# A change to a kernel

A Trainium2 kernel in raw Bass. Each change is traced through the code before it is run; then its result is given, and at the end why.

## The inputs

From the reference program:

~~~python
D_MODEL = 1024
BATCH = 1
SEQ = 512
DEPTH = 2
NORM_EPS = 1e-6
D_FF = 2816
D_MIX = D_MODEL
MLA_HEADS = 8
MLA_NOPE_DIM = 64
MLA_ROPE_DIM = 32
MLA_V_DIM = 64
MLA_QK_DIM = MLA_NOPE_DIM + MLA_ROPE_DIM
MLA_Q_RANK = 256
MLA_KV_RANK = 128
MLA_WIDTH = MLA_HEADS * MLA_V_DIM
ROPE_THETA = 10000.0
Q_BLOCK = 128
CONV_WIDTH = D_MIX // 4
CONV_KERNEL = 31
HY_WIDTH = D_MIX - MLA_WIDTH - CONV_WIDTH
HY_ORDER = 2
HY_SHORT_KERNEL = 3
HY_EMB_DIM = 33
HY_FILTER_DIM = 64
HY_FAST_DECAY_PCT = 0.3
HY_SLOW_DECAY_PCT = 1.5
HY_DECAY_TARGET = 1e-2
HY_FILTER_OUT = HY_ORDER * 2 * HY_WIDTH
IN_MLA_Q = MLA_Q_RANK
IN_MLA_KV = MLA_KV_RANK
IN_MLA_KPE = MLA_ROPE_DIM
IN_CONV = 2 * CONV_WIDTH
IN_HY = (HY_ORDER + 1) * HY_WIDTH
OFF_Q = 0
OFF_KV = OFF_Q + IN_MLA_Q
OFF_KPE = OFF_KV + IN_MLA_KV
OFF_CONV = OFF_KPE + IN_MLA_KPE
OFF_HY = OFF_CONV + IN_CONV
IN_COLS = OFF_HY + IN_HY
DEPTH_2 = 1
MEM_LEN = 256
HEAD_DIM = 64
NSA_HEADS = 16
NSA_KV_GROUPS = 4
CMP_LEN = 32
CMP_STRIDE = 16
def setup_inputs(seed=0):
    out = dict(first_inputs(seed))
    for name, value in second_inputs(seed + 1).items():
        if name != "x":
            out[name + "_2"] = value
    return out
def setup_inputs(seed=0):
    import zlib
    import numpy as np
    out = dict(_drawn_inputs(seed))
    spreads = {}
    factors = {'conv_ln_b': 2.895,
     'hy_filt_freq': 5.54,
     'g_mix_2': 3.128,
     'cmp_pos_k_2': 64.0,
     'cmp_pos_v_2': 64.0,
     'b_rg_a_2': 33.855,
     'b_rg_i_2': 8.0,
     'g_mem_2': 8.0,
     'g_mlp_2': 10.204,
     'g_final_2': 8.065,
     'conv_b_2': 3.632}
    for name, (base, spread) in spreads.items():
        noise = np.random.default_rng([zlib.crc32(name.encode()), seed]).standard_normal(out[name].shape)
        drawn = base * np.exp(spread * noise) if base else spread * noise
        out[name] = __import__('jax').numpy.asarray(drawn.astype(out[name].dtype))
    for name, factor in factors.items():
        out[name] = (out[name] * factor).astype(out[name].dtype)
    return out
~~~

## The kernel

This version passes the check below. Parts that the changes do not touch are left out, as marked.

~~~python
import itertools
import math
from contextlib import ExitStack
import numpy as np
import concourse.bass as bass
from concourse import mybir
F32 = mybir.dt.float32
F32R = mybir.dt.float32r
I32 = mybir.dt.int32
ALU = mybir.AluOpType
ACT = mybir.ActivationFunctionType
AX = mybir.AxisListType
P = 128
T = 512
TB = T // P
D = 1024
KC = D // P
F = 2816
PARTS = (12, 10)
DEPTH = 2
# ... lines 21 to 31 left out
HD = 64
NCMP = (T - 32) // 16 + 1
CPAD = 32
# ... lines 35 to 56 left out
def column_places():
    at, places = 0, {}
    for layer in range(DEPTH):
# ... lines 60 to 63 left out
        places[name] = at
        at += n
    return places, at
def stream():
# ... lines 68 to 72 left out
    def ffn(parts, per):
        for part in parts:
            add(8, per * part)
            add(part, 8)
# ... lines 77 to 100 left out
    before = FIRST[s - 1] if s else 0
# ... lines 102 to 104 left out
class Walk:
# ... lines 106 to 108 left out
    def gemm(self):
        self.n += 1
        self.m += 1
        return self.n - 1, self.m - 1
# ... lines 113 to 116 left out
    def bank(self):
        self.m += 1
        return self.m - 1
def at_turn(base, per, i):
    return base if i is None else i * per + base
def build(nc, d):
    places, ncols = column_places()
    plan, _ = stream()
    ctx = ExitStack()
    with ctx:
# ... lines 127 to 129 left out
        K1 = 1024
        KB2 = T * 4
        X_AT, U_AT, RING_AT = 0, 16 * K1, 48 * K1
        H_AT = 96 * K1
        TMP_AT = 144 * K1
        ROPE_AT = 166 * K1
        SMALL_AT = 170 * K1
        x = place("x", [P, KC, T], F32, X_AT)
        u_hi = place("u_hi", [P, KC, T], F32R, U_AT)
        u_lo = place("u_lo", [P, KC, T], F32R, U_AT + 16 * K1)
# ... lines 140 to 144 left out
        sq = [place(f"sq{i}", [P, T], F32, TMP_AT + i * KB2) for i in range(2)]
        std = place("std", [P, T], F32, TMP_AT + 2 * KB2)
        rinv = place("rinv", [P, T], F32, TMP_AT + 3 * KB2)
        full = [place(f"full{i}", [P, T], F32, TMP_AT + (4 + i) * KB2) for i in range(3)]
# ... lines 149 to 152 left out
        cols = place("cols", [P, ncols], F32, SMALL_AT)
        at = SMALL_AT + (ncols * 4 + 31) // 32 * 32
        ident = place("ident", [P, P], F32, at)
        ones = place("ones", [P, P], F32, at + 512)
        rot = place("rot", [P, P], F32, at + 1024)
        mx, nb, sums, e0, ri = (place(name, [P, 8, 8], F32, at + 1536 + 256 * k)
# ... lines 159 to 163 left out
        R_AT = 175 * K1
        def mid(name, shape, at, dt=F32):
            return place(name, shape, dt, at)
# ... lines 167 to 207 left out
        w_qn = mid("w_qn", [P, 2, HEADS * NOPE], R_AT + 8 * K1)
        w_qr = mid("w_qr", [P, 2, HEADS * ROPE], R_AT + 12 * K1)
        w_kvb = mid("w_kvb", [P, 2, T], TMP_AT + 7 * KB2)
        w_extra = [[mid(f"w_extra_{part}{j}", [P, KC * P], R_AT + (16 + 8 * j + 4 * e) * K1, F32R)
                    for e, part in enumerate(("hi", "lo"))] for j in range(2)]
        pt = [mid(f"pt{i}", [P, 1, TB, P], R_AT + 2 * i * K1) for i in range(4)]
        y2 = mid("y2", [P, KC, T], R_AT)
        gm0 = mid("gm0", [P, 2, T], R_AT + 16 * K1)
        w_ra = mid("w_ra", [P, 2, KC, P], H_AT)
        xc = [mid(f"xc{i}", [P, T], H_AT + (8 + 2 * i) * K1) for i in range(2)]
        kx = mid("kx", [P, 2, MEM], H_AT + 12 * K1)
# ... lines 219 to 225 stand in the diff
        mem_lo = mid("mem_lo", [P, KC, MEM], H_AT + 37 * K1, F32R)
        qx = mid("qx", [P, 2, T], R_AT + 16 * K1)
        ox = mid("ox", [P, 2, T], R_AT + 28 * K1)
        w_xo = mid("w_xo", [P, 2, D], R_AT + 20 * K1)
        gm2 = sg[1]
        prob_x = [mid(f"prob_x{i}", [P, MEM], TMP_AT + 4 * KB2 + i * MEM * 4) for i in range(6)]
        ptx = [mid(f"ptx{i}", [P, 4, P], H_AT + (40 + 2 * i) * K1) for i in range(2)]
        q2 = mid("q2", [P, KC, T], H_AT)
        k2 = mid("k2", [P, 2, GROUPS, T], H_AT + 16 * K1)
        v2 = mid("v2", [P, 2, TB, 2, P], H_AT + 32 * K1)
        w_c1 = place("w_c1", [P, 8, SLOT], F32, RING_AT)[:, :, KC * P:SLOT].rearrange("p s (c n) -> p s c n", n=256)
        c_dup = mid("c_dup", [P, GROUPS, T], H_AT + 4 * K1)
# ... lines 238 to 254 left out
        ring = banks[0:4]
# ... lines 256 to 271 left out
        taken = [sem(f"taken{i}") for i in range(4)]
        sq_ready = sem("sq_ready")
        sq_used = sem("sq_used")
        sum_done = sem("sum_done")
        rinv_ready = sem("rinv_ready")
        gate_ready = sem("gate_ready")
        hid_full = sem("hid_full")
        u_full = sem("u_full")
# ... lines 280 to 284 left out
        vec_ready = sem("vec_ready")
        act_ready = sem("act_ready")
# ... lines 287 to 346 left out
        def col(name, layer, k, rows=P):
            c = places[(name, layer) if layer is not None else name] + k
            return cols[0:rows, c:c + 1]
# ... lines 350 to 353 left out
        def wait_taken(eng, m, i=None):
            eng.wait_ge(taken[m % 4], at_turn(m // 4 + 1, 1, i))
# ... lines 356 to 401 left out
        TURN, VALUES = 3, 4
# ... lines 403 to 432 left out
        def _(pool):
            n = layer = 0
            for k, first, count in plan:
                def split(j, i=None, dst=None, back=SPLIT):
# ... lines 437 to 440 left out
                    if i is not None:
                        pool.sem_inc(pool_tick, 1)
                    if i is not None or m >= SPLIT:
                        pool.wait_ge(gemm_done, at_turn(m - back + 1, RING, i))
                        if i is not None:
                            pool.sem_inc(pool_tick, 1)
# ... lines 447 to 449 left out
                    for q in range(PIECES):
                        part = slice(q * size, q * size + size)
                        ins = pool.tensor_tensor(lo[:, part], raw[:, part], hi[:, part].bitcast(F32), ALU.subtract)
                    ins.then_inc(w_split, 1)
                if (k, count) == (8, 8) and layer < DEPTH:
                    for j in range(2):
                        split(j)
                    pool.wait_ge(vec_ready, 3 + 15 * layer + 6)
# ... lines 458 to 473 left out
        def _(pe):
            w = Walk()
            def open_bank(m, i=None):
                if i is not None or m >= 4:
                    pe.wait_ge(taken[m % 4], at_turn(m // 4, 1, i))
                return ring[m % 4]
# ... lines 480 to 495 left out
            def norm(tiles, size=T, split=True, m=None):
                m = w.bank() if m is None else m
                out = open_bank(m)
                for c in range(tiles):
                    pe.wait_ge(sq_ready, w.sq + 1)
                    pe.matmul(out[:, 0:size], ones[:, :], sq[w.sq % 2][:, 0:size], start=(c == 0),
                              stop=(c == tiles - 1)).then_inc(sq_used, 1)
                    w.sq += 1
                w.full += tiles
                w.norm += 1
                if split:
                    w.split += tiles
            def norm_x(split=True):
                m = w.bank()
                w.sq += KC
                w.full += KC
                w.norm += 1
                if split:
                    w.split += KC
                square_sums(m)
            def square_sums(m):
# ... lines 517 to 522 stand in the diff
                    if j == 0 and behind_first is not None:
                        behind_first()
                with pe.Fori(1, count // 4) as i:
                    for j in range(4):
                        body(j, i)
                w.n += count
                w.m += count
            def ffn(parts, per, steps=None, layer=0):
                at = 0
                m_sums = w.bank()
                w.sq += KC
                w.full += KC
                w.norm += 1
                w.split += KC
                for p, part in enumerate(parts):
                    behind = (lambda: square_sums(m_sums)) if p == 0 else None
                    def up(j, i):
                        ready = u_arrives if i is None and j == 0 and p == 0 else None
                        multiply(w.n + j, open_bank(w.m + j, i)[:, :], KC, lambda c: u_hi[:, c, :],
                                 lambda c: u_lo[:, c, :], i, ready)
                    for count in steps[p] if steps else (per * part,):
                        looped(count, up, behind)
                        behind = None
                        if steps:
                            filter_products(layer, at)
                            at += 1
                    def down(j, i):
                        ready = (lambda c: pe.wait_ge(h_ready, w.hid + c + 1)) if i is None and j == 0 else None
                        multiply(w.n + j, open_bank(w.m + j, i)[:, :], part, lambda c: h_hi[:, c, :],
                                 lambda c: h_lo[:, c, :], i, ready)
                    looped(8, down)
                    w.hid += part
                    if steps and p == 0:
                        filter_products(layer, at)
                        at += 1
# ... lines 558 to 589 left out
            def attention(units, beside_slot):
                u0, p0 = w.unit, w.part
                for m in range(w.m - 4, w.m):
                    wait_taken(pe, m)
                for s in range(len(units) + VALUES):
# ... lines 595 to 614 left out
                    if s >= VALUES and (s - VALUES) % 2 == 1:
                        both = [(units[s - VALUES - 1 + e], u0 + s - VALUES - 1 + e) for e in range(2)]
# ... lines 617 to 635 left out
            def pairs(units):
                u0, p0 = w.unit, w.part
                steps = len(units) // 2
# ... lines 639 to 647 left out
                for s in range(steps + 2):
# ... lines 649 to 672 left out
                    def project(gap, gaps):
                        nonlocal at
                        end = FIRST[s] + CHUNKS[s] * (gap + 1) // gaps if s < steps else at
                        for g in range(at, end):
# ... lines 677 to 682 left out
                            bank = beside[b % 2]
# ... lines 684 to 762 left out
            def mixer(layer):
# ... lines 764 to 829 left out
                outs = [open_bank(m) for a, m in at["back", 0]]
# ... lines 831 to 877 left out
                def beside_slot(s):
# ... lines 879 to 885 left out
                    elif s == 7:
                        pe.wait_ge(act_ready, w.act + 6)
                    elif s == 12:
                        pe.wait_ge(vec_ready, v0 + 8)
                        sums_of_squares(banks[3])
                    elif s == 15:
                        pe.wait_ge(vec_ready, v0 + 11)
# ... lines 893 to 898 left out
                    elif s == 26:
                        pe.wait_ge(vec_ready, v0 + 13)
# ... lines 901 to 908 left out
                pe.wait_ge(vec_ready, v0 + 7)
# ... lines 910 to 949 left out
            pe.wait_ge(consts_in, 16 * 3)
            pe.wait_ge(vec_ready, 1)
            w.vec += 1
            w.loads += 2
            for layer in range(DEPTH):
                ffn(PARTS, 2, STEPS1, layer)
                if layer == 0:
                    w.vec += 2
# ... lines 958 to 968 stand in the diff
                if t == 0:
                    pe.wait_ge(small_in, 16 * w.loads)
                wait_taken(pe, w.m - 3)
                for k in range(2):
                    a, m = w.small()
                    pe.matmul(open_bank(m)[:, :], w_ra[:, k, t, :], xc[t % 2][:, :], start=True,
                              stop=True).then_inc(aux_done, 1)
                if t == 4:
                    pe.wait_ge(mem_squared, 1)
                    a, m = w.small()
                    out = open_bank(m)
# ... lines 980 to 1004 left out
            def cross(k):
                if k < 8:
                    hp, i = divmod(k, TB)
                    if k == 0:
                        for m in range(kx_ready - 5, kx_ready + 1):
                            wait_taken(pe, m)
                        pe.wait_ge(vec_ready, w.vec)
# ... lines 1012 to 1122 left out
        def _(act):
            w = Walk()
            def done(n, i=None):
                act.wait_ge(gemm_done, at_turn(n + 1, 4, i))
            def take(dst, src, m, func=ACT.Copy, **kw):
                return act.activation(dst, src, func, **kw).then_inc(taken[m % 4], 1)
# ... lines 1129 to 1131 left out
            def to_high(dst):
                act.wait_ge(u_full, w.full + 1)
                act.activation(dst, full[w.split % 3][:, 0:dst.shape[-1]], ACT.Copy).then_inc(u_hi_ready, 1)
                w.full += 1
                w.split += 1
            def norm(srcs, dim, ready, highs=None, size=T, between=None, m=None):
                for c, s in enumerate(srcs):
                    ready(c)
                    if w.sq >= 2:
                        act.wait_ge(sq_used, w.sq - 1)
                    act.activation(sq[w.sq % 2][:, 0:size], s, ACT.Square).then_inc(sq_ready, 1)
                    w.sq += 1
                if between is not None:
                    between()
                m = w.bank() if m is None else m
                act.wait_ge(sq_used, w.sq)
                if w.norm:
                    act.wait_ge(rinv_ready, w.norm)
                take(std[:, 0:size], ring[m % 4][:, 0:size], m, ACT.Sqrt, scale=1.0 / dim, bias=col("eps", None, 0))
                w.norm += 1
                if highs is None:
                    w.full += len(srcs)
                else:
                    for dst in highs:
                        to_high(dst)
            def norm_x(ready, scaled_later=False, split=True, over_operands=False):
                for c in range(KC):
                    ready(c)
                    if w.sq >= 2:
                        act.wait_ge(sq_used, w.sq - 1)
                    act.activation(sq[w.sq % 2][:, :], x[:, c, :], ACT.Square).then_inc(sq_ready, 1)
                    w.sq += 1
                    if scaled_later and not over_operands:
                        to_high(u_hi[:, c, :])
                if over_operands:
                    for c in range(KC):
                        to_high(u_hi[:, c, :])
                m = w.bank()
                w.sums += 1
                act.wait_ge(sum_done, w.sums)
                if w.norm:
                    act.wait_ge(rinv_ready, w.norm)
                take(std[:, :], ring[m % 4][:, :], m, ACT.Sqrt, scale=1.0 / D, bias=col("eps", None, 0))
                w.norm += 1
                if not split:
                    w.full += KC
                elif not scaled_later:
                    for c in range(KC):
                        to_high(u_hi[:, c, :])
            def high_tiles(a=0, b=KC):
                return [u_hi[:, c, :] for c in range(a, b)]
            def x_updated(c):
                wait_taken(act, w.m - KC + c)
# ... lines 1185 to 1188 left out
            def ffn(parts, per, steps=None, layer=0):
                at = 0
                for p, part in enumerate(parts):
                    first = 0
                    def chunk(i, c):
                        if per == 2:
                            wait_taken(act, w.m + 2 * c, i)
                            act.activation(sg[c % 2][:, :], full[c % 2][:, :], ACT.Silu).then_inc(gate_ready, 1)
                        else:
                            m = w.m + c
                            done(w.n + c, i)
                            act.activation(sg[c % 2][:, :], ring[m % 4][:, :], ACT.Relu)\
                               .then_inc(act_ready, 1)
                        act.wait_ge(hid_full, at_turn(w.hid + c + 1, 4 // per, i))
                        act.sem_inc(act_tick, 1)
                        dst = h_hi[:, first + c, :] if i is None else \
                            h_hi[:, bass.ds(i * (4 // per) + first + c, 1), :].rearrange("p o t -> p (o t)")
                        act.activation(dst, htmp[c % 2][:, :], ACT.Copy).then_inc(h_hi_ready, 1)
                    def turn(i):
                        for c in range(4 // per):
                            chunk(i, c)
                    for count in steps[p] if steps else (per * part,):
                        looped(count, 4, turn)
                        w.n += count
                        w.m += count
                        w.hid += count // per
                        first += count // per
                        if steps:
                            filter_sines(layer, at)
                            at += 1
                    if per == 1:
                        w.act += part
                    w.n += 8
                    w.m += 8
                    if steps and p == 0:
                        filter_sines(layer, at)
                        at += 1
# ... lines 1226 to 1270 left out
            def attention(units, beside_slot):
                u0, p0 = w.unit, w.part
                for s in range(len(units) + TURN):
# ... lines 1274 to 1284 left out
                    if s < len(units):
# ... lines 1286 to 1291 left out
                        act.activation(keep[:, 0:n], sc[:, 0, 0:n], ACT.Exp, bias=nb[:, j, 0:1],
                                       scale=u["scale"], accum_out=sums[:, j, 0:1]).then_inc(exp_done, 1)
# ... lines 1294 to 1297 left out
            def pairs(units):
                u0, p0, i0 = w.unit, w.part, w.item
                steps = len(units) // 2
                marks, m_out = {}, None
                turns = turns_before = 0
                for s in range(steps + 2):
# ... lines 1304 to 1333 left out
                    for e in range(2):
# ... lines 1335 to 1343 left out
                        if s < steps:
# ... lines 1345 to 1351 left out
                            for b in range(2):
                                act.activation(keep[b][:, 0:n_], sc[:, b, 0:n_], ACT.Exp, bias=nb[:, j, b:b + 1],
                                               scale=u["scale"], accum_out=sums[:, j, b:b + 1])\
# ... lines 1355 to 1361 left out
            def mixer(layer):
# ... lines 1363 to 1378 left out
                def square(src):
# ... lines 1380 to 1435 left out
                def deviation(src, used, dim):
                    act.wait_ge(sq_used, used)
                    act.wait_ge(rinv_ready, w.norm)
                    act.activation(std[:, :], src, ACT.Sqrt, scale=1.0 / dim, bias=col("eps", None, 0)).then_inc(root_in, 1)
                    w.norm += 1
                def high(c, src, full_at):
                    act.wait_ge(u_full, full_at)
                    act.activation(u_hi[:, c, :], src, ACT.Copy).then_inc(u_hi_ready, 1)
# ... lines 1444 to 1447 left out
                def beside_slot(s):
                    if s < 6:
                        h = s + 2
                        act.wait_ge(rope_put, 3 * layer + 3)
                        act.activation(q_all[NOPE:QK, h, :], htmp[h // 4][ROPE * (h % 4):ROPE * (h % 4) + ROPE, :],
                                       ACT.Copy).then_inc(act_ready, 1)
                    elif s in (8, 10):
                        act.wait_ge(vec_ready, v0 + 8 + (s - 8) // 2)
# ... lines 1456 to 1458 left out
                    elif s in (17, 18):
                        act.wait_ge(vec_ready, v0 + 12 + s - 17)
# ... lines 1461 to 1468 left out
                    elif s in (27, 28):
                        act.wait_ge(vec_ready, v0 + 14 + s - 27)
                        act.activation(y_conv[:, s - 27, :], y_conv[:, s - 27, :], ACT.Silu,
                                       bias=col("ln_b", layer, s - 27)).then_inc(act_ready, 1)
                    elif s == 29:
                        for t in range(2):
                            act.wait_ge(act_ready, w.act + 7 + t)
# ... lines 1476 to 1496 left out
            load_filter(0)
            act.wait_ge(consts_in, 16 * 3)
            w.vec += 1
            for layer in range(DEPTH):
                if layer:
                    load_filter(layer)
                norm_x((lambda c: None) if layer == 0 else x_updated, scaled_later=True)
                ffn(PARTS, 2, STEPS1, layer)
# ... lines 1505 to 1520 stand in the diff
                w.gemm()
                n, m = w.gemm()
                done(n)
                if t >= 2:
                    act.wait_ge(vec_ready, v0 + t - 1)
                take(gg[t % 2][:, :], ring[m % 4][:, :], m, ACT.Gelu_apprx_tanh)
                n, m = w.gemm()
                done(n)
                if t >= 1:
                    act.wait_ge(vec_ready, v0 + t)
                take(gm1[:, :], ring[m % 4][:, :], m, ACT.Sigmoid)
                for k, (dst, b) in enumerate(((rs, "b_a"), (isg, "b_i"))):
# ... lines 1533 to 1538 left out
                act.activation(th[:, :], rs[:, :], ACT.Tanh, scale=lamt[:, 7, t:t + 1]).then_inc(act_ready, 1)
                act.wait_ge(act_ready, w.act + 1)
                act.activation(sqt[:, :], th[:, :], ACT.Sqrt).then_inc(act_ready, 1)
# ... lines 1542 to 1549 left out
                elif t == 3:
                    act.wait_ge(mem_in, 16)
                    act.activation(mem_sq[:, :, :], mem_t[:, :, :], ACT.Square).then_inc(mem_squared, 1)
# ... lines 1553 to 1560 left out
            act.wait_ge(vec_ready, w.vec)
# ... lines 1562 to 1576 left out
            def cross(k):
# ... lines 1578 to 1584 left out
                if k < 8:
                    for e in range(2):
# ... lines 1587 to 1590 left out
                        act.activation(prob_x[x_ % 6][:, :], score_x[e][:, 0:MEM], ACT.Exp, bias=nb[:, x_ % 8, 0:1],
                                       scale=HD ** -0.5, accum_out=sums[:, x_ % 8, 0:1]).then_inc(x_exp, 1)
            for side in range(2):
                if side == 1:
                    act.wait_ge(vec_ready, w.vec)
# ... lines 1596 to 1630 left out
                else:
                    small_load(w_xo[:, :, :], d["w_xo"])
                    for e in range(2):
                        dst = v_cmp[CPAD * e:CPAD * e + NCMP, :, e, :]
# ... lines 1635 to 1674 left out
        def _(dve):
            w = Walk()
            links = [0]
            def step(ins):
                links[0] += 1
                ins.then_inc(dve_link, 1)
                return links[0]
            def link(ins):
                dve.wait_ge(dve_link, step(ins))
            def done(n, i=None):
                dve.wait_ge(gemm_done, at_turn(n + 1, 4, i))
# ... lines 1686 to 1690 left out
            def norm(srcs, gains, outs=None, lows=None, highs=None, size=T, signal=None, gathered=False, m=None,
                     root=None):
                if root is None:
                    m = w.bank() if m is None else m
                    if not gathered:
                        w.sq += len(srcs)
                    wait_taken(dve, m)
                else:
                    dve.wait_ge(root_in, root)
                if w.full:
                    dve.wait_ge(u_full, w.full)
                if w.hid:
                    dve.wait_ge(hid_full, w.hid)
                dve.reciprocal(rinv[:, 0:size], std[:, 0:size]).then_inc(rinv_ready, 1)
                w.norm += 1
                dve.wait_ge(rinv_ready, w.norm)
                count = len(srcs)
                for c in range(count + 1):
                    if c < count:
                        if outs is not None:
                            out = outs[c]
                        else:
                            out = full[(w.split + c) % 3][:, 0:size]
                            if w.split + c >= 3:
                                dve.wait_ge(u_ready, w.split + c - 2)
                        dve.scalar_tensor_tensor(out, srcs[c], gains(c), rinv[:, 0:size], ALU.mult,
                                                 ALU.mult).then_inc(signal or u_full, 1)
                    if c >= 1 and outs is None:
                        dve.wait_ge(u_hi_ready, w.split + c)
                        dve.tensor_tensor(lows[c - 1], full[(w.split + c - 1) % 3][:, 0:size],
                                          highs[c - 1].bitcast(F32), ALU.subtract).then_inc(u_ready, 1)
                w.full += count
                if outs is None:
                    w.split += count
            def x_tiles():
                return [x[:, c, :] for c in range(KC)]
            def norm_x(name, layer, gathered=True):
                norm(x_tiles(), lambda c: col(name, layer, c), lows=[u_lo[:, c, :] for c in range(KC)],
                     highs=[u_hi[:, c, :] for c in range(KC)], gathered=gathered)
            def pass_over_x(scale, gains=None, over_operands=False):
                def scaled(c):
# ... lines 1732 to 1735 left out
                    dve.tensor_scalar(full[(w.split + c) % 3][:, :], x[:, c, :], gains(c), None,
                                      ALU.mult).then_inc(u_full, 1)
                def low(c):
                    dve.wait_ge(u_hi_ready, w.split + c + 1)
                    dve.tensor_tensor(u_lo[:, c, :], full[(w.split + c) % 3][:, :],
                                      u_hi[:, c, :].bitcast(F32), ALU.subtract).then_inc(u_ready, 1)
                at_once = gains is not None and not over_operands
                for c in range(KC + 1):
                    if c < KC:
                        tile = x[:, c, :]
                        if scale is not None:
                            n, m = w.gemm()
                            done(n)
                            dve.scalar_tensor_tensor(tile, ring[m % 4][:, :], scale, tile, ALU.mult,
                                                     ALU.add).then_inc(taken[m % 4], 1)
# ... lines 1751 to 1753 left out
                    if c:
                        dve.wait_ge(sq_ready, w.sq + 1)
                        square = sq[w.sq % 2][:, :]
                        if c == 1:
                            dve.tensor_copy(std[:, :], square).then_inc(sq_used, 1)
                        else:
                            dve.wait_ge(sq_used, w.sq)
                            dve.tensor_tensor(std[:, :], std[:, :], square, ALU.add).then_inc(sq_used, 1)
# ... lines 1762 to 1770 left out
                if gains is not None:
                    w.full += KC
                    w.split += KC
                    m = w.bank()
                    wait_taken(dve, m)
                    dve.wait_ge(u_full, w.full)
                    if w.hid:
                        dve.wait_ge(hid_full, w.hid)
# ... lines 1779 to 1784 stand in the diff
                    body(i)
            def add_to_x(scale):
                def turn(i):
                    for j in range(4):
                        m = w.m + j
                        tile = x[:, j, :] if i is None else \
                            x[:, bass.ds(i * 4 + j, 1), :].rearrange("p o t -> p (o t)")
                        done(w.n + j, i)
                        dve.scalar_tensor_tensor(tile, ring[m % 4][:, :], scale, tile, ALU.mult,
                                                 ALU.add).then_inc(taken[m % 4], 1)
# ... lines 1795 to 1801 stand in the diff
                    def chunk(i, c):
                        turn_size = 4 // per
                        hid = htmp[c % 2][:, :]
                        if per == 2:
                            gate, up = w.m + 2 * c, w.m + 2 * c + 1
                            done(w.n + 2 * c, i)
                            dve.tensor_tensor(full[c % 2][:, :], ring[gate % 4][:, :], rinv[:, :],
                                              ALU.mult).then_inc(taken[gate % 4], 1)
                            done(w.n + 2 * c + 1, i)
                            dve.tensor_tensor(hid, ring[up % 4][:, :], rinv[:, :],
                                              ALU.mult).then_inc(taken[up % 4], 1)
# ... lines 1813 to 1815 left out
                        else:
                            m = w.m + c
                            dve.wait_ge(act_ready, at_turn(w.act + c + 1, 4, i))
                            dve.tensor_tensor(full[c % 2][:, :], sg[c % 2][:, :], rinv[:, :],
                                              ALU.mult).then_inc(taken[m % 4], 1)
# ... lines 1821 to 1823 left out
                        dst = h_lo[:, first + c, :] if i is None else \
# ... lines 1825 to 1833 left out
                    for count in steps[p] if steps else (per * part,):
# ... lines 1835 to 1837 left out
                        w.hid += count // per
                        first += count // per
                        if per == 2:
                            w.gate += count // per
                        if steps:
                            filter_angles(layer, at)
                            at += 1
                    if per == 1:
                        w.act += part
                    scale = 0.5 if per == 2 else 1.0
                    if p < len(parts) - 1:
                        add_to_x(scale)
# ... lines 1850 to 1855 stand in the diff
                link(dve.tensor_scalar(n, a, 1.0 / (2.0 * math.pi), MAGIC, ALU.mult, ALU.add))
                link(dve.tensor_scalar(n, n, MAGIC, None, ALU.subtract))
                for part in TWO_PI:
                    link(dve.scalar_tensor_tensor(a, n, -part, a, ALU.mult, ALU.add))
            def clamp_angle(a):
                return dve.tensor_scalar(a, a, 3.1415925, -3.1415925, ALU.min, ALU.max)
            def filter_angles(layer, at):
                if at == 0 and layer == 0:
# ... lines 1864 to 1869 left out
                    dve.wait_ge(vec_ready, w.vec)
# ... lines 1871 to 1873 left out
                elif 1 <= at < 4:
# ... lines 1875 to 1878 left out
                    elif layer == 0:
                        dve.wait_ge(act_ready, w.act)
# ... lines 1881 to 1910 left out
            def rotate(raw, outs, cos, sin, rows, cols_, m_raw, temps=sq, mark=None):
# ... lines 1912 to 1919 left out
                dve.tensor_tensor(t2, ring[m % 4][0:rows, 0:cols_], sin, ALU.mult)\
                   .then_inc(taken[m % 4], 1)
                dve.wait_ge(dve_link, links[0])
                wait_taken(dve, m)
                for k, (out, r0) in enumerate(outs):
# ... lines 1925 to 1928 left out
                    ins = dve.tensor_tensor(out, a_, b_, ALU.add)
# ... lines 1930 to 1932 left out
            def attention(units, take_tile, beside_slot):
                u0, p0, i0 = w.unit, w.part, w.item
# ... lines 1935 to 1941 left out
                        dve.tensor_scalar(nb[:, j, 0:1], mx[:, j, 0:1], -u["scale"], None, ALU.mult)\
# ... lines 1943 to 1960 left out
            def pairs(units, take_tile):
                u0, p0, i0 = w.unit, w.part, w.item
                steps = len(units) // 2
# ... lines 1964 to 1993 left out
                        dve.scalar_tensor_tensor(nb[:, j, 0:2], mx[:, j, 0:2], -u["scale"],
                                                 floors[:, 2 * u["i"]:2 * u["i"] + 2], ALU.mult, ALU.min)\
# ... lines 1996 to 2042 left out
            def mixer(layer):
# ... lines 2044 to 2057 left out
                def convolve(count):
                    for t, tap in itertools.islice(taps, count):
# ... lines 2060 to 2063 left out
                        else:
                            ins = dve.scalar_tensor_tensor(acc, src, c("conv_w", TAPS * t + tap), acc,
# ... lines 2066 to 2106 left out
                def gated(o, ch):
# ... lines 2108 to 2118 left out
                    ins = dve.scalar_tensor_tensor(tmp, parity(hy[:, k, :]), weighed[:, k:k + 1],
# ... lines 2120 to 2127 left out
                def rope(i, raw, cos, sin, turned_, mark=None):
# ... lines 2129 to 2133 left out
                    ins = dve.tensor_tensor(t2, turned_, sin, ALU.mult)
# ... lines 2135 to 2191 left out
                def inverted(i, quarter):
                    part = slice(P * quarter, P * quarter + P)
                    if quarter == 0:
                        dve.wait_ge(root_in, 4 * layer + i)
                        dve.wait_ge(u_full, w.full)
                        dve.wait_ge(vec_ready, w.vec)
                    ins = dve.reciprocal(rinv[:, part], std[:, part])
                    if quarter == 3:
                        ins.then_inc(rinv_ready, 1)
# ... lines 2201 to 2206 left out
                def beside_slot(s):
# ... lines 2208 to 2220 left out
                    elif s in (19, 20):
                        dve.wait_ge(rinv_ready, w.norm)
                        scaled(hy[:, s - 15, :], c("g_out", s - 13)).then_inc(u_full, 1)
# ... lines 2224 to 2226 left out
                    elif s in (26, 27):
                        dve.wait_ge(rinv_ready, w.norm)
# ... lines 2229 to 2237 left out
                dve.wait_ge(rinv_ready, w.norm)
                dve.wait_ge(act_ready, w.act)
                for t in range(2):
                    scaled(y_conv[:, t, :], c("g_out", 4 + t)).then_inc(u_full, 1)
                w.full += 2
                for t in range(2):
                    low(4 + t, y_conv[:, t, :])
                norm([y_mla[:, k, :] for k in range(4)], lambda k: c("g_out", k),
                     lows=[u_lo[:, k, :] for k in range(4)], highs=[u_hi[:, k, :] for k in range(4)],
                     root=4 * layer + 4)
                pass_over_x(1.0, lambda k: col("g_ffn2", layer, k), over_operands=True)
            arrived(dve.memset(ones[:, :], 1.0))
            dve.wait_ge(consts_in, 16 * 3)
            w.loads += 2
            pass_over_x(None, lambda k: col("g_ffn1", 0, k))
# ... lines 2253 to 2280 stand in the diff
            def causal_conv(t):
                m = mark(t)
                dve.wait_ge(gemm_done, n0 + 3 * t + 1)
                src, acc = ring[m % 4], xc[t % 2]
                link(dve.tensor_scalar(acc[:, :], src[:, :], col("conv_w2", None, 4 * t + 3),
                                       col("conv_b2", None, t), ALU.mult, ALU.add))
                for k in (2, 1):
                    link(dve.scalar_tensor_tensor(acc[:, 3 - k:T], src[:, 0:T - 3 + k], col("conv_w2", None, 4 * t + k),
                                                  acc[:, 3 - k:T], ALU.mult, ALU.add))
                dve.scalar_tensor_tensor(acc[:, 3:T], src[:, 0:T - 3], col("conv_w2", None, 4 * t),
                                         acc[:, 3:T], ALU.mult, ALU.add).then_inc(taken[m % 4], 1)
            causal_conv(0)
            for t in range(KC):
# ... lines 2294 to 2300 left out
                dve.wait_ge(act_ready, w.act + 2)
# ... lines 2302 to 2312 left out
                if t == 4:
                    wait_taken(dve, mark(4) + 5)
                    link(dve.reciprocal(rinv[:, 0:MEM], std[:, 0:MEM]))
                if t in (4, 5):
                    for c in range(4 * (t - 4), 4 * (t - 4) + 4):
                        ins = dve.scalar_tensor_tensor(mem_t[:, c, :], mem_t[:, c, :], col("g_mem", None, c),
                                                       rinv[:, 0:MEM], ALU.mult, ALU.mult)
                    if t == 5:
                        ins.then_inc(mem_scaled, 1)
                if t == 6:
                    dve.wait_ge(mem_high, 1)
                    for c in (0, 4):
# ... lines 2325 to 2330 stand in the diff
            dve.wait_ge(small_in, 16 * w.loads)
            done(w.n - 1)
            step(dve.memset(k_cmp[:, :, :, :], 0.0))
            step(dve.memset(v_cmp[:, :, :, :], 0.0))
            step(dve.memset(floors[:, 0:8:2], 1e30))
            link(dve.tensor_scalar(floors[:, 1:8:2], cols[:, places["padfloor"]:places["padfloor"] + TB], -HD ** -0.5,
                                   None, ALU.mult))
            flat = GROUPS * NCMP
            def cross(k):
# ... lines 2340 to 2361 left out
            for side in range(2):
# ... lines 2363 to 2374 left out
                for k in range(2):
                    outs = [(k2[HD * half:HD * half + HD, side, 2 * k + par, :], HD * par)
# ... lines 2377 to 2468 left out
def layout(a):
    k = shape_constants()
    w = {8: [], 10: [], 12: []}
    def ffn(i, name):
        gate, up, down = (a[f"{name}_w_{x}"][i] for x in ("gate", "up", "down"))
        first = 0
        for part in PARTS:
            c = slice(P * first, P * (first + part))
            pair = np.stack([_blocks(gate[:, c], KC), _blocks(up[:, c], KC)], 1)
            w[8].append(pair.reshape(2 * part, P, D))
            w[part].append(_blocks(down[c], part))
            first += part
# ... lines 2481 to 2510 left out
    cols = []
# ... lines 2512 to 2564 left out
~~~

## The check

Each version is built for the chip and then run in the instruction-level simulator with its race detector on. The run must end, and the outputs must be finite and agree with the reference within bounds. A version can fail by a data race, a semaphore race, a deadlock, NaN or inf, wrong values, a read of memory that it has not written, or a refusal by the build. The simulator fills memory that was never written with NaN and refuses most reads of bytes that still belong to an earlier tile. The race detector takes semaphore waits and drains, with what follows from them, as order. Queue order serves between TensorE's matmuls and transposes, except in the row-tile case below; on another engine it does not order a compute instruction's write after an earlier compute instruction's read, whatever the distance. It also counts as data races, when nothing orders them, two engines on one PSUM bank and 32-partition quadrant, reads included; two matmuls from different row tiles of one tiling mode into one bank and quadrant; and two Pool instructions in which different Q7 cores both read or both write the same 16 partitions, the cores being counted from each operand's start partition. A wait on an engine's compute instruction covers its earlier compute instructions. Most reads of SBUF or PSUM bytes last written under another tensor's name are refused, padding included.

## Change 1, to the kernel above

~~~diff
--- before.py
+++ after.py
@@ -219,7 +219,8 @@
         vx = mid("vx", [P, 2, MEM], H_AT + 14 * K1)
         rs, sqt, gm1, rw, ra, rh = (mid(name, [P, T], H_AT + (16 + 2 * i) * K1)
                                     for i, name in enumerate(("rs", "sqt", "gm1", "rw", "ra", "rh")))
-        lamt = mid("lamt", [P, 8, KC], H_AT + 28 * K1)
+        both = mid("both", [P, T], R_AT + 28 * K1)
+        lamt = mid("lamt", [P, 10, KC], R_AT + 30 * K1)
         mem_t = mid("mem_t", [P, KC, MEM], R_AT + 20 * K1)
         mem_sq = mid("mem_sq", [P, KC, MEM], H_AT + 29 * K1)
         mem_hi = mid("mem_hi", [P, KC, MEM], H_AT + 29 * K1, F32R)
@@ -517,6 +518,19 @@
                 out = open_bank(m)
                 pe.wait_ge(sq_used, w.sq)
                 pe.matmul(out[:, :], ones[:, :], std[:, :], start=True, stop=True).then_inc(sum_done, 1)
+            def norm_twice():
+                both_m, first_m = w.bank(), w.bank()
+                q0 = w.sq
+                w.sq += 2 * KC
+                w.full += KC
+                w.norm += 2
+                w.split += KC
+                for e, (m, sums_) in enumerate(((both_m, std), (first_m, both))):
+                    out = open_bank(m)
+                    pe.wait_ge(sq_used, q0 + 2 * KC - 3 + e)
+                    pe.matmul(out[:, :], ones[:, :], sums_[:, :], start=True, stop=False)
+                    pe.wait_ge(sq_ready, q0 + 2 * KC - 1 + e)
+                    pe.matmul(out[:, :], ones[:, :], sq[(q0 + e) % 2][:, :], start=False, stop=True).then_inc(sum_done, 1)
             def looped(count, body, behind_first=None):
                 for j in range(4):
                     body(j, None)
@@ -958,11 +972,10 @@
                     w.act += 2
                 mixer(layer)
                 ffn(PARTS, 2)
-            norm_x(split=False)
-            norm(KC)
+            norm_twice()
             w.loads += 1
             w.vec += 1
-            w.act += 2
+            w.act += 5
             for t in range(KC):
                 for k in range(3):
                     of_u(u_arrives if t == 0 and k == 0 else None)
@@ -1505,16 +1518,35 @@
                 mixer(layer)
                 norm_x(x_updated, scaled_later=True, over_operands=True)
                 ffn(PARTS, 2)
-            norm_x(x_updated, split=False)
-            u0 = w.full
-            norm([x[:, c, :] for c in range(KC)], D, lambda c: act.wait_ge(u_full, u0 - KC + c + 1), high_tiles())
+            gain = cols[:, places["g_final1"]:places["g_final1"] + KC]
+            act.activation(lamt[:, 0, :], cols[:, places["lam"]:places["lam"] + KC], ACT.Abs)\
+               .then_inc(act_ready, 1)
+            act.activation(lamt[:, 6, :], gain, ACT.Square).then_inc(act_ready, 1)
+            act.activation(lamt[:, 9, 0:1], col("eps", None, 0), ACT.Square).then_inc(act_ready, 1)
+            act.wait_ge(act_ready, w.act + 3)
+            act.activation(lamt[:, 1, :], lamt[:, 0, :], ACT.Exp, scale=-1.0).then_inc(act_ready, 1)
+            act.activation(lamt[:, 6, :], lamt[:, 6, :], ACT.Sqrt, bias=col("eps", None, 0)).then_inc(act_ready, 1)
+            w.act += 5
+            act.wait_ge(act_ready, w.act)
+            for c in range(KC):
+                x_updated(c)
+                for e in range(2):
+                    act.wait_ge(sq_used, w.sq - 1)
+                    act.activation(sq[w.sq % 2][:, :], x[:, c, :], ACT.Square,
+                                   scale=1.0 if e else lamt[:, 6, c:c + 1]).then_inc(sq_ready, 1)
+                    w.sq += 1
+            for e, (root, bias) in enumerate(((std, lamt[:, 9, 0:1]), (both, col("eps", None, 0)))):
+                m = w.bank()
+                w.sums += 1
+                act.wait_ge(sum_done, w.sums)
+                if e == 0:
+                    act.wait_ge(rinv_ready, w.norm)
+                take(root[:, :], ring[m % 4][:, :], m, ACT.Sqrt, scale=1.0 / D, bias=bias)
+            w.norm += 2
+            for dst in high_tiles():
+                to_high(dst)
             small_load(w_ra[:, :, :, :], d["w_ra"])
             act.dma_start(mem_t[:, :, :], d["mem_t"]).then_inc(mem_in, 16)
-            act.activation(lamt[:, 0, :], cols[:, places["lam"]:places["lam"] + KC], ACT.Abs)\
-               .then_inc(act_ready, 1)
-            act.wait_ge(act_ready, w.act + 1)
-            act.activation(lamt[:, 1, :], lamt[:, 0, :], ACT.Exp, scale=-1.0).then_inc(act_ready, 1)
-            w.act += 2
             w.vec += 1
             v0 = w.vec
             for t in range(KC):
@@ -1779,6 +1811,48 @@
                     dve.reciprocal(rinv[:, :], std[:, :]).then_inc(rinv_ready, 1)
                     w.norm += 1
                     dve.wait_ge(rinv_ready, w.norm)
+            def lambda_rate():
+                w.act += 5
+                dve.wait_ge(act_ready, w.act)
+                lam = cols[:, places["lam"]:places["lam"] + KC]
+                e, s, t_, z, p = (lamt[:, k, :] for k in (1, 2, 3, 4, 5))
+                link(dve.tensor_scalar(t_, e, 2.0, None, ALU.add))
+                link(dve.reciprocal(t_, t_))
+                link(dve.tensor_tensor(s, e, t_, ALU.mult))
+                link(dve.tensor_tensor(z, s, s, ALU.mult))
+                link(dve.tensor_scalar(p, z, 1.0 / 17, 1.0 / 15, ALU.mult, ALU.add))
+                for k in (13, 11, 9, 7, 5, 3, 1):
+                    link(dve.tensor_tensor(p, p, z, ALU.mult))
+                    link(dve.tensor_scalar(p, p, 1.0 / k, None, ALU.add))
+                link(dve.tensor_tensor(p, p, s, ALU.mult))
+                link(dve.tensor_scalar(t_, lam, -1.0, 0.0, ALU.mult, ALU.max))
+                link(dve.scalar_tensor_tensor(t_, p, 2.0, t_, ALU.mult, ALU.add))
+                link(dve.tensor_scalar(lamt[:, 7, :], t_, 4.0, None, ALU.mult))
+                link(dve.tensor_tensor(lamt[:, 8, :], cols[:, places["g_final1"]:places["g_final1"] + KC],
+                                       cols[:, places["g_mix2"]:places["g_mix2"] + KC], ALU.mult))
+                w.vec += 1
+                dve.sem_inc(vec_ready, 1)
+            def pass_over_both(scale):
+                for c in range(KC + 1):
+                    if c < KC:
+                        n, m = w.gemm()
+                        done(n)
+                        dve.scalar_tensor_tensor(x[:, c, :], ring[m % 4][:, :], scale, x[:, c, :], ALU.mult,
+                                                 ALU.add).then_inc(taken[m % 4], 1)
+                        wait_taken(dve, m)
+                    if 1 <= c < KC:
+                        for sums_ in (std, both):
+                            dve.wait_ge(sq_ready, w.sq + 1)
+                            square = sq[w.sq % 2][:, :]
+                            if c == 1:
+                                dve.tensor_copy(sums_[:, :], square).then_inc(sq_used, 1)
+                            else:
+                                dve.wait_ge(sq_used, w.sq - 1)
+                                dve.tensor_tensor(sums_[:, :], sums_[:, :], square, ALU.add).then_inc(sq_used, 1)
+                            w.sq += 1
+                    if c == 1:
+                        lambda_rate()
+                w.sq += 2
             def looped(turns, body):
                 body(None)
                 with dve.Fori(1, turns) as i:
@@ -1795,7 +1869,7 @@
                 looped(2, turn)
                 w.n += 8
                 w.m += 8
-            def ffn(parts, per, gains=None, steps=None, layer=0):
+            def ffn(parts, per, gains=None, steps=None, layer=0, both_norms=False):
                 at = 0
                 for p, part in enumerate(parts):
                     first = 0
@@ -1850,6 +1924,8 @@
                         if steps:
                             filter_angles(layer, at)
                             at += 1
+                    elif both_norms:
+                        pass_over_both(scale)
                     else:
                         pass_over_x(scale, gains)
             def reduce_angle(a, n):
@@ -2253,28 +2329,12 @@
             for layer in range(DEPTH):
                 ffn(PARTS, 2, None, STEPS1, layer)
                 mixer(layer)
-                ffn(PARTS, 2, (lambda k: col("g_ffn1", layer + 1, k)) if layer < DEPTH - 1 else None)
-            norm(x_tiles(), lambda c: col("g_final1", None, c), outs=x_tiles(), gathered=True)
-            norm_x("g_mix2", None, gathered=False)
+                ffn(PARTS, 2, (lambda k: col("g_ffn1", layer + 1, k)) if layer < DEPTH - 1 else None,
+                    both_norms=layer == DEPTH - 1)
+            norm(x_tiles(), lows=[u_lo[:, c, :] for c in range(KC)],
+                 highs=[u_hi[:, c, :] for c in range(KC)], gains=lambda c: lamt[:, 8, c:c + 1], gathered=True)
+            first_m = w.bank()
             w.loads += 1
-            w.act += 2
-            dve.wait_ge(act_ready, w.act)
-            lam = cols[:, places["lam"]:places["lam"] + KC]
-            e, s, t_, z, p = (lamt[:, k, :] for k in (1, 2, 3, 4, 5))
-            link(dve.tensor_scalar(t_, e, 2.0, None, ALU.add))
-            link(dve.reciprocal(t_, t_))
-            link(dve.tensor_tensor(s, e, t_, ALU.mult))
-            link(dve.tensor_tensor(z, s, s, ALU.mult))
-            link(dve.tensor_scalar(p, z, 1.0 / 17, 1.0 / 15, ALU.mult, ALU.add))
-            for k in (13, 11, 9, 7, 5, 3, 1):
-                link(dve.tensor_tensor(p, p, z, ALU.mult))
-                link(dve.tensor_scalar(p, p, 1.0 / k, None, ALU.add))
-            link(dve.tensor_tensor(p, p, s, ALU.mult))
-            link(dve.tensor_scalar(t_, lam, -1.0, 0.0, ALU.mult, ALU.max))
-            link(dve.scalar_tensor_tensor(t_, p, 2.0, t_, ALU.mult, ALU.add))
-            link(dve.tensor_scalar(lamt[:, 7, :], t_, 4.0, None, ALU.mult))
-            w.vec += 1
-            dve.sem_inc(vec_ready, 1)
             n0, m0, v0 = w.n, w.m, w.vec
             def mark(t):
                 return m0 + 5 * t + (1 if t > 4 else 0)
@@ -2325,6 +2385,14 @@
                         dve.tensor_tensor(mem_lo[:, c:c + 4, :], mem_t[:, c:c + 4, :],
                                           mem_hi[:, c:c + 4, :].bitcast(F32), ALU.subtract).then_inc(mem_low, 1)
             w.n, w.m, w.aux = n0 + 3 * KC, m0 + 5 * KC + 1, w.aux + 2 * KC + 1
+            wait_taken(dve, first_m)
+            dve.sem_inc(sq_used, 2)
+            dve.reciprocal(both[:, :], both[:, :]).then_inc(rinv_ready, 1)
+            w.norm += 1
+            dve.wait_ge(rinv_ready, w.norm)
+            for c in range(KC):
+                step(dve.scalar_tensor_tensor(x[:, c, :], x[:, c, :], col("g_final1", None, c), both[:, :], ALU.mult,
+                                              ALU.mult))
             w.loads += 8
             w.n += 6
             w.m += 6
~~~

### Trace

1. Hunks, in order.
- Placement: new `both` [P,512] F32 at R_AT+28K; `lamt` moves from H_AT+28K to R_AT+30K with 10 rows.
- PE: `norm_twice` is added. It takes two banks and reads `std`, `both` and `sq`, touching `sq_used`, `sq_ready`, `sum_done`. It replaces `norm_x`+`norm`; `w.act` goes +5.
- ACT: five small activations into `lamt` rows 0, 6, 9, 1, 6; two squares per x tile; two Sqrt takes, to `std` and `both`.
- DVE: `lambda_rate`, `pass_over_both`, and a `both_norms` flag in `ffn`. One `norm` uses gain `lamt[:,8]`. The removed lambda block now lives in `lambda_rate`.
- DVE after the t loop: `sem_inc(sq_used, 2)`, reciprocal of `both`, and x scaled in place.

2. Does the new algebra hold? The first norm gives y = g·x/√(ms+e). The second divides by √(mean(y²)+e). Multiplying through, the combined divisor is √(mean(g²x²)+e·ms+e²) = √(mean((g²+e)x²)+e²). Row 6 is Square(gain), then Sqrt with bias eps, so √(g²+e). Row 9 is eps². The e=0 square uses `scale=lamt[:, 6, c:c + 1]`, and its Sqrt uses bias row 9. Row 8 is g_final1·g_mix2. The identity is exact, and 1e-12 is an ordinary fp32 number.

3. Space. `mem_t` is 8·256·4 = 8 KiB from R_AT+20K and ends at 28K. `both` takes 28–30K, and `lamt` takes 320 B from 30K. R_AT is 175K, so the last byte is near 205K+320, below the end of `ox` (R_AT+32K = 207K), which already fits.

4. Who else holds R_AT+28..32K? `w_extra[1][lo]` does, and so does `ox`. The Pool splits into `w_extra` at `(k, count) == (8, 8)` with `layer < DEPTH`, the last time at the last mixer's output product. ACT's first `lamt` write follows its last ffn chunk, which waits `hid_full`, fed by later `gemm_done` values; PE products are in order, so the `w_extra` reads are over. DVE's first write to `both` waits `done(n)` of the down product. `ox` belongs to the cross stage, after the loop. `both` stays live until the new x scaling; `y2` (0–16K), `gm0` (16–20K) and `mem_t` (20–28K) miss it. Lines 167 to 207 are left out, so other tenants there are not visible.

5. Why not H_AT for `lamt`? The down products still read h while the new early writes occur. R_AT avoids it.

6. ACT small operations. Increments 1–3 are rows 0, 6, 9; `wait_ge(act_ready, w.act + 3)` precedes Exp from row 0 and the in-place Sqrt of row 6. After `w.act += 5` the wait covers both before the squares read row 6. PE and DVE also add 5. All inputs come from `cols`, waited by `consts_in`. Per-partition scale and bias are [P,1] SBUF operands, legal for ScalarE.

7. Square traffic, base q0. ACT tile 0 writes idx 0 (scaled) and idx 1 (plain); idx 2 waits `sq_used >= q0+1`, the release of idx 0. At c=1 DVE waits `sq_ready` q0+1, copies into `std`; then q0+2, copies into `both`. At c=2, `w.sq`=q0+2: the wait for q0+1 covers the `std` copy; then q0+3 waits q0+2, the `both` copy. At c=7 the indices are 12 and 13, waits q0+11 and q0+12, and `sq_used` ends q0+14. `w.sq += 2` gives q0+16. ACT idx 14 waits q0+13, idx 15 waits q0+14. Each accumulation and each slot reuse has its predecessor.

8. PE side. e=0 waits `sq_used` q0+13: the `std` add of idx 12. Then `sq_ready` q0+15, reading `sq[q0%2]`, which is idx 14. e=1 waits q0+14 and q0+16 and reads `both`, then idx 15. start=True/stop=False then start=False/stop=True stays in one bank per sum, with no other group there. Only the second product increments `sum_done`, which covers the first too.

9. Could ACT's Sqrt overwrite a sum still being read? `act.wait_ge(sum_done, w.sums)` precedes each take; the first covers the `std` product, the second the `both` product. Prior reads of `std` by reciprocal are covered by the e=0 `rinv_ready` wait.

10. Can the pass block? DVE at c=1 waits for tile 0's squares. ACT needs `x_updated(0)`, incremented at c=0, and `act_ready`, its own. `lambda_rate` at c=1 waits five increments that ACT issued before any square. There is no cycle. Banks: PE takes two, ACT two, DVE one in `norm` and one as `first_m`, before `m0` is read. All agree.

11. `lambda_rate` chain: every operation is a `link`, the last being row 8, then `sem_inc(vec_ready, 1)`. `w.vec` rises once on DVE as before, once on PE and ACT. Its scratch rows 2–5 miss rows 6 and 9. No count was lost with the removed block.

12. The DVE `norm`: `wait_taken(both_m)`, `u_full`, `hid_full`, then the reciprocal of `std`. `full` tiles number 8, so `u_full` +8; ACT's `to_high` gives `full` and `split` +8, and PE adds 8 to each. `rinv_ready` rises by one now and one after the loop, while ACT's `w.norm` rises by two at once.

13. Does ACT wait `rinv_ready` at its full count inside the t loop? That would stop it, since DVE at t=4 waits `mark(4) + 5`. The memory norm's Sqrt lies in lines left out. The printed DVE side uses `link` for that reciprocal, with no `rinv_ready` increment, and the `std` overwrite is already ordered: `to_high` waits `u_full`, which follows DVE's `rinv_ready` wait. A similar exposure exists for `sq_used`, two short until after the loop; printed loop lines put memory squares in `mem_sq`, not `sq`.

14. Late section. `wait_taken(dve, first_m)` means ACT's Sqrt into `both` is done and PE's reads of `sq` with it; so `sem_inc(sq_used, 2)` reaches q0+16 safely. The reciprocal is followed by its `rinv_ready` wait. x is overwritten after its reads in `norm`: the `u_hi_ready` waits imply `u_full`, hence completion. ACT's squares precede `sum_done`. The eight x steps touch separate tiles and the following `link` on `floors` waits them all. The `k_cmp`/`v_cmp` memsets come without such a wait; a clash with `both` would need those tiles under `ox`, yet they are set before the cross stage writes `ox` and are needed afterwards. Their placement lines are left out.

15. Does anyone need normalized x during the t loop? The visible loop uses `u_hi`, `u_lo`, `xc` and gates; x next matters for the residual addition. Names: `both` inside PE `attention` is local to that function, so `norm_twice` sees the tile.

16. Weighing: counts, slots and algebra close. The riskiest new access is the late in-place work on `both` and x, closed by `wait_taken(dve, first_m)` and the `rinv_ready` wait. The remaining risk is a hidden loop wait on `rinv_ready` or `sq_used`, or a hidden tenant of R_AT+28K. The forecast is a pass.

Verdict before the run: it passes the check (chance of passing: 82 in 100).

### Result

The version passed the check. It also gave the right result on a Trainium2 chip.

## Why change 1 passed

A near version failed with a semaphore race:

~~~text
SemaphoreRace: PE (I-12116) increments semaphore 113:sq_used from 88 to 89 and is not ordered after Activation (I-19112)'s wait for it >= 88, which can be met by DVE (I-23407) (incremented it to 88) and also by this update: on hardware the wait may pass after either.
~~~

From that version to this one:

~~~diff
--- before.py
+++ after.py
@@ -531,5 +531,5 @@
                     pe.matmul(out[:, :], ones[:, :], sums_[:, :], start=True, stop=False)
                     pe.wait_ge(sq_ready, q0 + 2 * KC - 1 + e)
-                    pe.matmul(out[:, :], ones[:, :], sq[(q0 + e) % 2][:, :], start=False, stop=True).then_inc(sq_used, 1)
+                    pe.matmul(out[:, :], ones[:, :], sq[(q0 + e) % 2][:, :], start=False, stop=True).then_inc(sum_done, 1)
             def looped(count, body, behind_first=None):
                 for j in range(4):
@@ -1538,5 +1538,6 @@
             for e, (root, bias) in enumerate(((std, lamt[:, 9, 0:1]), (both, col("eps", None, 0)))):
                 m = w.bank()
-                act.wait_ge(sq_used, w.sq - 1 + e)
+                w.sums += 1
+                act.wait_ge(sum_done, w.sums)
                 if e == 0:
                     act.wait_ge(rinv_ready, w.norm)
@@ -2386,4 +2387,5 @@
             w.n, w.m, w.aux = n0 + 3 * KC, m0 + 5 * KC + 1, w.aux + 2 * KC + 1
             wait_taken(dve, first_m)
+            dve.sem_inc(sq_used, 2)
             dve.reciprocal(both[:, :], both[:, :]).then_inc(rinv_ready, 1)
             w.norm += 1
~~~

The fragile place is the last two squares. DVE releases only fourteen of sixteen `sq` tiles, so `sq_used` stops at q0+14, and PE consumes the last two itself. ACT's final square waits `act.wait_ge(sq_used, w.sq - 1)`, which is q0+14. That value must mean that DVE has added tile 13 into `both` and freed the slot.

The near version made PE's closing products increment `sq_used`. The first one waits for its bank, for `sq_used` q0+13 and for `sq_ready` q0+15, the last posted by square 14. Nothing orders it after ACT's wait before square 15, or after DVE's increment to q0+14. The message fits 88 = q0+14: DVE's increment to 88 and PE's can each meet that wait. If PE's came first, square 15 could overwrite the slot of tile 13 while DVE still reads it (not run on a chip).

Here `.then_inc(sum_done, 1)` moves the signal to its own semaphore, and ACT waits `act.wait_ge(sum_done, w.sums)`. DVE supplies the missing two by `dve.sem_inc(sq_used, 2)` after `wait_taken(dve, first_m)`, hence after ACT's sixteen square waits. The deciding rule is behind the message: an increment that can meet a `>=` wait in place of one that the wait counted must be ordered after that wait or after the increments that it counted.

The trace in hindsight. The forecast was right. Steps 7 and 8 give the deciding counts: DVE ends at q0+14, square 15 waits for that value, and the closing products increment `sum_done`. Step 14 places the late increment behind `wait_taken(dve, first_m)`. The trace never asked which engines may increment `sq_used` toward ACT's last wait, which is the fault of the near version. Steps 4, 13 and 14 rested partly on left-out lines: tenants above R_AT+28K, loop waits on `rinv_ready` or `sq_used`, and the placement of `k_cmp` and `v_cmp`. The pass settles these for the checker, and the chip gave the right result.

To carry over. When a change lets a second engine consume the last tiles of a ring, check that its completion signal cannot meet a pending wait meant for the first engine's release. Give it another semaphore, and bring the shared count up only after those waits have passed or after the increments that they count.
